# A change to a kernel

A Trainium2 kernel in Tile for eight cores. Each change is traced through the code before it is run; then its result is given, and at the end why.

## The inputs

From the reference program:

~~~python
D_MODEL = 1024
BATCH = 1
SEQ = 1024
DEPTH = 1
MIX_WIDTH = D_MODEL
ATT_WIDTH = MIX_WIDTH // 2
GMLP_WIDTH = MIX_WIDTH - ATT_WIDTH
ATT_HEAD_DIM = 64
N_ATT_HEADS = ATT_WIDTH // ATT_HEAD_DIM
N_GMLP_GROUPS = 8
GMLP_GROUP_DIM = GMLP_WIDTH // N_GMLP_GROUPS
CHUNK = 128
Q_BLOCK = 128
D_FF = 2816
CONV_WIDTH = 3
EPS = 1e-6
Q_END = ATT_WIDTH
K_END = 2 * ATT_WIDTH
V_END = 3 * ATT_WIDTH
U_END = V_END + GMLP_WIDTH
G_END = U_END + GMLP_WIDTH
IN_COLS = G_END + N_ATT_HEADS
kernel_name = "fox_gmlp_convffn_hybrid"
_drawn_inputs = setup_float32
def setup_float32(seed: int = 0) -> dict:
    key = jax.random.key(0)
    ks = jax.random.split(key, 16)
    f32 = jnp.float32
    x = jax.random.normal(ks[0], (BATCH, SEQ, D_MODEL), f32)
    norm_mix_g = 1.0 + 0.02 * jax.random.normal(ks[1], (DEPTH, D_MODEL), f32)
    w_in = jax.random.normal(ks[2], (DEPTH, D_MODEL, IN_COLS), f32) * D_MODEL ** -0.5
    b_forget = 2.0 + 0.5 * jax.random.normal(ks[3], (DEPTH, N_ATT_HEADS), f32)
    gmlp_norm_g = 1.0 + 0.02 * jax.random.normal(ks[4], (DEPTH, GMLP_WIDTH), f32)
    w_spatial = jax.random.normal(ks[5], (DEPTH, N_GMLP_GROUPS, CHUNK, CHUNK), f32) * CHUNK ** -0.5
    b_spatial = 1.0 + 0.1 * jax.random.normal(ks[6], (DEPTH, N_GMLP_GROUPS, CHUNK), f32)
    w_out = jax.random.normal(ks[7], (DEPTH, MIX_WIDTH, D_MODEL), f32) * MIX_WIDTH ** -0.5
    norm_ffn_g = 1.0 + 0.02 * jax.random.normal(ks[8], (DEPTH, D_MODEL), f32)
    w_up = jax.random.normal(ks[9], (DEPTH, D_MODEL, 2 * D_FF), f32) * D_MODEL ** -0.5
    conv_w = jax.random.normal(ks[10], (DEPTH, CONV_WIDTH, 2 * D_FF), f32) * CONV_WIDTH ** -0.5
    conv_b = 0.01 * jax.random.normal(ks[11], (DEPTH, 2 * D_FF), f32)
    w_down = jax.random.normal(ks[12], (DEPTH, D_FF, D_MODEL), f32) * D_FF ** -0.5
    norm_final_g = 1.0 + 0.02 * jax.random.normal(ks[13], (D_MODEL,), f32)
    return {"x": x, "norm_mix_g": norm_mix_g, "w_in": w_in, "b_forget": b_forget,
            "gmlp_norm_g": gmlp_norm_g, "w_spatial": w_spatial, "b_spatial": b_spatial,
            "w_out": w_out, "norm_ffn_g": norm_ffn_g, "w_up": w_up, "conv_w": conv_w,
            "conv_b": conv_b, "w_down": w_down, "norm_final_g": norm_final_g}
def setup_float32(seed=0):
    import zlib
    import numpy as np
    out = dict(_drawn_inputs(seed))
    spreads = {}
    factors = {'norm_mix_g': 3.543,
     'gmlp_norm_g': 8.0,
     'norm_ffn_g': 4.552,
     'conv_b': 22.153,
     'norm_final_g': 7.537}
    for name, (base, spread) in spreads.items():
        noise = np.random.default_rng([zlib.crc32(name.encode()), seed]).standard_normal(out[name].shape)
        drawn = base * np.exp(spread * noise) if base else spread * noise
        out[name] = __import__('jax').numpy.asarray(drawn.astype(out[name].dtype))
    for name, factor in factors.items():
        out[name] = (out[name] * factor).astype(out[name].dtype)
    return out
def setup_inputs():
    return {k: jnp.asarray(v).astype(jnp.bfloat16) for k, v in setup_float32(0).items()}
~~~

## The kernel

This version passes the check below.

~~~python
import concourse.bass as bass
from concourse import mybir
from concourse.libnrt import PhysicalAddress
from concourse.replica_groups import get_dma_mask_from_physical, logical_to_physical_core_id
from concourse.kernels.custom_comms.mesh import tile_mesh_allgather_device, tile_mesh_alltoall_device
AF = mybir.ActivationFunctionType
ALU = mybir.AluOpType
AX = mybir.AxisListType
BF = mybir.dt.bfloat16
F32 = mybir.dt.float32
G8 = [list(range(8))]
EPS = 1e-6
NEG = -1.0e30
def input_shard_spec():
    eight = ("core_a", "core_b", "hbm")
    return {
        "w_spatial": (None, eight, None, None),
        "b_spatial": (None, eight, None),
        "gmlp_norm_g": (None, eight),
        "b_forget": (None, eight),
    }
def kernel(tc, ins, outs):
    nc = tc.nc
    out = outs[0][0]
    x = ins["x"][0]
    w_in = ins["w_in"][0]
    w_out = ins["w_out"][0]
    w_up = ins["w_up"][0]
    w_down = ins["w_down"][0]
    E = mybir.EngineType
    with tc.sbuf_pool(name="sb", bufs=1) as sb, tc.sbuf_pool(name="wk", bufs=2) as wk, tc.psum_pool(
        name="pp", bufs=8
    ) as pp, tc.manual_schedule(engines={E.PE, E.Activation, E.DVE, E.SP}):
        TAGS = {"ps": 4, "nat": 3, "po": 1}
        def ps(dt=F32, shape=(128, 512), tag="ps"):
            return pp.tile(list(shape), dt, tag=tag, name=tag, bufs=TAGS[tag])
        identf = sb.tile([128, 128], F32, name="identf")
        ident = sb.tile([128, 128], BF, name="ident")
        triu = sb.tile([128, 128], F32, name="triu")
        onesf = sb.tile([128, 128], F32, name="onesf")
        onesb = sb.tile([1, 128], BF, name="onesb")
        maskq = sb.tile([128, 128], BF, name="maskq")
        pairs = sb.tile([128, 128], F32, name="pairs")
        quads = sb.tile([128, 128], F32, name="quads")
        epst = sb.tile([128, 1], F32, name="epst")
        zb = sb.tile([128, 512], BF, name="zb")
        w_in_sb = sb.tile([128, 8, 321], BF, name="w_in_sb", tag="early0")
        w_out_sb = sb.tile([128, 8, 1024], BF, name="w_out_sb")
        w_up_sb = sb.tile([128, 8, 704], BF, name="w_up_sb")
        w_dn_sb = [sb.tile([128, 3, 1024], BF, name=f"wd{r}") for r in range(6)] + [None, None]
        xt = sb.tile([128, 4, 1024], BF, name="xt", tag="early1")
        xr = [sb.tile([128, 512], BF, name=f"xr{h}") for h in range(2)]
        rows = sb.tile([17, 128], BF, name="rows")
        prow = sb.tile([1, 1024 + 65], BF, name="prow")
        cw = sb.tile([4, 704], BF, name="cw")
        wsp = sb.tile([128, 128], BF, name="wsp")
        gate = sb.tile([1, 8], BF, name="gate")
        nc.scalar.preload_act_table_set("natural_log_exp_and_others")
        nc.sync.dma_start(out=xt[:, 0, :], in_=x[0:128, :])
        nc.sync.dma_start(out=xt[:, 1, :], in_=x[128:256, :])
        nc.sync.dma_start(out=rows[0:8, :], in_=ins["norm_mix_g"][0].rearrange("(t p) -> t p", p=128))
        nc.sync.dma_start(out=xt[:, 2, :], in_=x[256:384, :])
        nc.sync.dma_start(out=rows[8:16, :], in_=ins["norm_ffn_g"][0].rearrange("(t p) -> t p", p=128))
        nc.sync.dma_start(out=rows[16:17, :], in_=ins["b_spatial"][0])
        nc.sync.dma_start(out=xt[:, 3, :], in_=x[384:512, :])
        pid = nc.sync.partition_id()
        nc.vector.memset(zb[:], 0.0)
        nc.vector.memset(identf[:], 0.0)
        nc.vector.memset(onesf[:], 1.0)
        nc.vector.memset(onesb[:], 1.0)
        nc.vector.memset(epst[:], EPS)
        nc.gpsimd.affine_select(out=identf[:], in_=identf[:], compare_op=ALU.not_equal, fill=1.0, base=0,
                                pattern=[[-1, 128]], channel_multiplier=1)
        nc.vector.tensor_copy(ident[:], identf[:])
        nc.gpsimd.affine_select(out=maskq[:], in_=zb[:, 0:128], compare_op=ALU.is_ge, fill=NEG, base=0,
                                pattern=[[-1, 128]], channel_multiplier=1)
        nc.gpsimd.affine_select(out=triu[:], in_=onesf[:], compare_op=ALU.is_ge, fill=0.0, base=0,
                                pattern=[[1, 128]], channel_multiplier=-1)
        for m, n in ((pairs, 64), (quads, 32)):
            for a in range(0, 128, n):
                nc.gpsimd.tensor_copy(m[a:a + n, :].rearrange("p (b f) -> p b f", f=n),
                                      identf[a:a + n, a:a + n].unsqueeze(1).to_broadcast([n, 128 // n, n]))
        def load_xr(h):
            for c in range(2):
                nc.sync.dma_start(out=xr[h][c * 64:(c + 1) * 64, :],
                                  in_=x[bass.ds(pid * 64 + h * 512, 64), c * 512:(c + 1) * 512])
        w_in_v = w_in.rearrange("(t p) c -> p t c", p=128)
        def load_w_in():
            nc.sync.dma_start(out=w_in_sb[:, :, 320:321], in_=w_in_v[:, :, bass.ds(pid + 2560, 1)])
            for dst, src in ((128, 1536), (192, 2048), (256, 1024), (0, 0), (64, 512)):
                nc.sync.dma_start(out=w_in_sb[:, :, dst:dst + 64], in_=w_in_v[:, :, bass.ds(pid * 64 + src, 64)])
        nc.gpsimd.dma_start(out=prow[:, 0:64], in_=ins["gmlp_norm_g"][:, :])
        nc.gpsimd.dma_start(out=prow[:, 64:65], in_=ins["b_forget"][:, :])
        nc.gpsimd.dma_start(out=wsp[:], in_=ins["w_spatial"][0, 0])
        nc.gpsimd.dma_start(out=prow[:, 65:65 + 1024], in_=ins["norm_final_g"][:].unsqueeze(0))
        def load_cw():
            for a in range(2):
                nc.sync.dma_start(out=cw[0:3, a * 352:(a + 1) * 352],
                                  in_=ins["conv_w"][0][:, bass.ds(pid * 352 + a * 2816, 352)])
                nc.sync.dma_start(out=cw[3:4, a * 352:(a + 1) * 352],
                                  in_=ins["conv_b"][0:1, bass.ds(pid * 352 + a * 2816, 352)])
        def load_w_out():
            for r in range(0, 8, 4):
                for a in range(2):
                    w_o = w_out[a * 512 + r * 64:a * 512 + r * 64 + 256, :].rearrange("(r p) n -> p r n", p=64)
                    nc.sync.dma_start(out=w_out_sb[a * 64:(a + 1) * 64, r:r + 4], in_=w_o)
        def load_w_up():
            w_up_v = w_up.rearrange("(t p) c -> p t c", p=128)
            for a in range(2):
                nc.sync.dma_start(out=w_up_sb[:, :, a * 352:(a + 1) * 352],
                                  in_=w_up_v[:, :, bass.ds(pid * 352 + a * 2816, 352)])
        def load_w_dn(r0, r1):
            for r in range(r0, r1):
                if r >= 6:
                    w_dn_sb[r] = sb.tile([128, 3, 1024], BF, name=f"wd{r}", tag=f"early{r - 6}")
                nc.sync.dma_start(out=w_dn_sb[r][:, 0:2, :],
                                  in_=w_down[r * 352:r * 352 + 256, :].rearrange("(t p) n -> p t n", p=128))
                nc.sync.dma_start(out=w_dn_sb[r][0:96, 2, :], in_=w_down[r * 352 + 256:r * 352 + 352, :])
        def hold(i, ap):
            nc.sync.dma_start(out=gate[:, i:i + 1], in_=ap)
        par = sb.tile([128, 17], F32, name="par")
        bc65 = sb.tile([128, 65], F32, name="bc65")
        wsT = sb.tile([128, 128], BF, name="wsT")
        def params0():
            p0 = ps()
            nc.tensor.matmul(p0[:, 0:17], lhsT=rows[:], rhs=ident[0:17, 0:17], start=True, stop=True)
            nc.vector.tensor_copy(par[:], p0[:, 0:17])
        def params1():
            p1 = ps()
            nc.tensor.matmul(p1[:, 0:65], lhsT=onesb[:], rhs=prow[:, 0:65], start=True, stop=True)
            nc.vector.tensor_copy(bc65[:], p1[:, 0:65])
            p2 = ps(BF, (128, 1024))
            nc.tensor.transpose(p2[:, 0:128], wsp[:], ident[:])
            nc.vector.tensor_tensor(wsT[:], p2[:, 0:128], triu[:], ALU.mult)
        qa = sb.tile([66, 1024], BF, name="qa")
        ka = sb.tile([66, 1024], BF, name="ka")
        vaug = sb.tile([128, 8, 65], BF, name="vaug")
        uv = sb.tile([128, 8, 128], BF, name="uv")
        z = sb.tile([128, 8], F32, name="z")
        nlf = sb.tile([128, 8], F32, name="nlf")
        pref = sb.tile([128, 9], F32, name="pref")
        chl = sb.tile([128, 8, 2], BF, name="chl")
        mixN = [sb.tile([128, 4, 128], BF, name=f"mixN{h}") for h in range(2)]
        mixT = [sb.tile([128, 512], BF, name=f"mixT{h}") for h in range(2)]
        mixr = [sb.tile([128, 8, 64], BF, name=f"mixr{h}") for h in range(2)]
        h2 = [sb.tile([128, 512], F32, name=f"h2_{h}") for h in range(2)]
        hs0 = [sb.tile([128, 512], BF, name=f"hs0_{h}") for h in range(2)]
        hs = [sb.tile([128, 512], BF, name=f"hsend{h}") for h in range(2)]
        xT = [sb.tile([128, 8, 512], BF, name=f"xT{h}", tag=f"xT{h}") for h in range(2)]
        hr = [sb.tile([128, 8, 512], BF, name=f"hrecv{h}") for h in range(2)]
        hc = sb.tile([128, 6, 2 + 1024], BF, name="hc")
        acts = [sb.tile([128, 3, 512], BF, name=f"acts{h}") for h in range(2)]
        actr = [sb.tile([128, 8, 3, 64], BF, name=f"actr{h}") for h in range(2)]
        osend = [sb.tile([128, 512], BF, name="os0"), sb.tile([128, 2, 256], BF, name="os1")]
        h2q = sb.tile([128, 2, 256], F32, name="h2q")
        gfinq = sb.tile([128, 256], F32, name="gfinq")
        cwT = sb.tile([128, 6, 4], F32, name="cwT")
        gfin = sb.tile([128, 512], F32, name="gfin")
        def fills():
            nc.vector.memset(pref[:, 0:1], 0.0)
            nc.gpsimd.memset(qa[64:66, :], 1.0)
            nc.gpsimd.memset(vaug[:, :, 64:65], 1.0)
            nc.gpsimd.memset(hc[:, :, 0:2], 0.0)
            for h in range(2):
                nc.gpsimd.memset(acts[h][96:128, 2, :], 0.0)
        def rsqrt_mean(dst, src, dim):
            nc.scalar.activation(dst, src, AF.Ln, scale=1.0 / dim, bias=epst[:])
            nc.scalar.activation(dst, dst, AF.Exp, scale=-0.5)
        def sumsq(src):
            junk = wk.tile([128, 512], BF, name="junk2", tag="junk2")
            s1 = wk.tile([128, 1], F32, name="s1", tag="s1")
            nc.scalar.activation(junk[:], src, AF.Square, accum_out=s1[:])
            return s1
        def row_rstd(s1, pr=None):
            p = ps(tag="nat")
            nc.tensor.matmul(p[:, 0:1], lhsT=(pairs if pr is None else pr)[:], rhs=s1[:], start=True, stop=True)
            s3 = wk.tile([128, 1], F32, name="s3", tag="s3")
            rsqrt_mean(s3[:], p[:, 0:1], 1024.0)
            return s3
        nts = {}
        def nt_hn(key, src, s3):
            nts[key] = wk.tile([128, 512], BF, name="hn", tag="hn")
            nc.vector.tensor_scalar(nts[key][:], src, s3[:], None, ALU.mult)
        def nt_tr(key):
            tp = ps(BF, (128, 4, 2, 64), "nat")
            for d in range(4):
                nc.tensor.transpose(tp[:, d], nts[key][:, d * 128:(d + 1) * 128], ident[:])
            nts[key] = tp
        def nt_ev(key, gain, dst):
            nc.vector.tensor_tensor(dst.rearrange("p (c d f) -> p d c f", c=2, d=4), nts[key][:],
                                    gain.rearrange("p (c d) -> p d c", c=2).unsqueeze(3).to_broadcast(
                                        [128, 4, 2, 64]), ALU.mult)
        def gather(dst, src):
            tile_mesh_allgather_device(tc, dst, src, "R p f -> S p R f", replica_groups=G8)
        xs = {}
        def x_sq(t):
            junk = wk.tile([128, 1024], BF, name="junk4", tag="ptT", bufs=3)
            s1 = wk.tile([128, 1], F32, name="s1x", tag="s1x", bufs=4)
            s3 = wk.tile([128, 1], F32, name="s3x", tag="s3x", bufs=4)
            nc.scalar.activation(junk[:], xt[:, t, :], AF.Square, accum_out=s1[:])
            rsqrt_mean(s3[:], s1[:], 1024.0)
            xs[t] = s3
        def x_hn(t):
            hn = wk.tile([128, 1024], BF, name="hn4", tag="pt", bufs=3)
            nc.vector.tensor_scalar(hn[:], xt[:, t, :], xs[t][:], None, ALU.mult)
            xs[t] = hn
        def x_tr(t):
            tp = ps(BF, (128, 8, 128))
            for k in range(8):
                nc.tensor.transpose(tp[:, k], xs[t][:, k * 128:(k + 1) * 128], ident[:])
            xs[t] = tp
        def x_ev(t):
            nc.vector.tensor_tensor(xT[0][:, :, t * 128:(t + 1) * 128], xs[t][:],
                                    par[:, 0:8].unsqueeze(2).to_broadcast([128, 8, 128]), ALU.mult)
        def stage0_send(h):
            nt_ev("x", par[:, 0:8], hs0[h][:])
            tile_mesh_allgather_device(tc, xT[h][:].rearrange("p k (r f) -> p k r f", r=8),
                                       hs0[h][:].rearrange("p (k f) -> p k f", k=8), "R p k f -> S p k R f",
                                       replica_groups=G8)
        def warm(n, src):
            p = ps()
            for i in range(n):
                nc.tensor.matmul(p[:], lhsT=zb[:, 0:128], rhs=src, start=(i == 0), stop=(i == n - 1))
        pns = {}
        def nat(h, t, k0=0, k1=8):
            if t % 2 == 0 and k0 == 0:
                pns[h, t // 2] = ps(F32, (128, 2, 193), "nat")
            pn = pns[h, t // 2]
            for kt in range(k0, k1):
                nc.tensor.matmul(pn[:, t % 2, :], lhsT=xT[h][:, kt, t * 128:(t + 1) * 128],
                                 rhs=w_in_sb[:, kt, 128:321], start=(kt == 0), stop=(kt == 7))
        def zadd(h, tt):
            T = 4 * h + 2 * tt
            nc.vector.tensor_scalar(z[:, T:T + 2], pns[h, tt][:, :, 192], bc65[:, 64:65], None, ALU.add)
        def vcopy(h):
            for tt in range(2):
                T = 4 * h + 2 * tt
                nc.vector.tensor_copy(vaug[:, T:T + 2, 0:64], pns[h, tt][:, :, 128:192])
        def gelu(h, tt):
            T = 4 * h + 2 * tt
            nc.scalar.activation(uv[:, T:T + 2, :], pns[h, tt][:, :, 0:128], AF.Gelu_apprx_tanh)
        def qk(h, k0, k1):
            if k0 == 0:
                pns[h, "q"] = ps()
            for kt in range(k0, k1):
                nc.tensor.matmul(pns[h, "q"][:], lhsT=w_in_sb[:, kt, 0:128], rhs=xT[h][:, kt, :],
                                 start=(kt == 0), stop=(kt == 7))
        def qk_out(h, i):
            cols = slice(h * 512, h * 512 + 512)
            pq = pns[h, "q"]
            if i == 0:
                nc.scalar.mul(qa[0:64, cols], pq[0:64, :], 0.125)
            else:
                nc.scalar.copy(ka[0:64, cols], pq[64:128, :])
        def forget1(h):
            t4 = slice(4 * h, 4 * h + 4)
            ab = wk.tile([128, 4], F32, name="ab", tag="ab")
            ex = wk.tile([128, 4], F32, name="ex", tag="ex")
            ln = wk.tile([128, 4], F32, name="ln", tag="ln")
            mn = wk.tile([128, 4], F32, name="mn", tag="mn")
            nc.vector.tensor_scalar(mn[:], z[:, t4], 0.0, None, ALU.min)
            nc.vector.scalar_tensor_tensor(ab[:], mn[:], 2.0, z[:, t4], ALU.mult, ALU.subtract)
            nc.scalar.activation(ex[:], ab[:], AF.Exp)
            nc.scalar.activation(ln[:], ex[:], AF.Ln, bias=1.0)
            pns[h, "f"] = (ln, mn)
        def forget2(h):
            t4 = slice(4 * h, 4 * h + 4)
            ln, mn = pns[h, "f"]
            nc.vector.tensor_tensor(nlf[:, t4], ln[:], mn[:], ALU.subtract)
            nc.vector.tensor_tensor_scan(pref[:, 4 * h + 1:4 * h + 5], onesf[:, 0:4], nlf[:, t4],
                                         pref[:, 4 * h:4 * h + 1], ALU.mult, ALU.add)
        def forget3(h):
            t4 = slice(4 * h, 4 * h + 4)
            pc = ps()
            nc.tensor.matmul(pc[:, 0:4], lhsT=triu[:], rhs=nlf[:, t4], start=True, stop=False)
            nc.tensor.matmul(pc[:, 0:4], lhsT=onesf[:], rhs=pref[:, t4], start=False, stop=True)
            nc.vector.tensor_copy(chl[:, t4, 0], pc[:, 0:4])
            nc.vector.tensor_tensor(chl[:, t4, 1], pc[:, 0:4], chl[:, t4, 0], ALU.subtract)
        def crow_mm(h):
            pr = ps()
            for t in range(4):
                nc.tensor.matmul(pr[64:66, t * 128:(t + 1) * 128], lhsT=chl[:, 4 * h + t, :], rhs=ident[:],
                                 start=True, stop=True)
            pns[h, "c"] = pr
        def crow_out(h):
            nc.vector.tensor_copy(ka[64:66, h * 512:h * 512 + 512], pns[h, "c"][64:66, :])
        vns = [None, None]
        def gmlp1a_v(h):
            t4 = slice(4 * h, 4 * h + 4)
            sq = wk.tile([128, 4, 64], F32, name="sq", tag="sq")
            nc.gpsimd.tensor_tensor(sq[:], uv[:, t4, 64:128], uv[:, t4, 64:128], ALU.mult)
            sg_ss = wk.tile([128, 4], F32, name="sg_ss", tag="sg_ss")
            nc.vector.reduce_sum(sg_ss[:], sq[:], axis=AX.X)
            pns[h, "ss"] = sg_ss
            vg = wk.tile([128, 4, 64], F32, name="vg", tag="vg")
            nc.gpsimd.tensor_tensor(vg[:], uv[:, t4, 64:128], bc65[:, 0:64].unsqueeze(1).to_broadcast([128, 4, 64]),
                                    ALU.mult)
            pns[h, "vg"] = vg
        def gmlp1a_s(h):
            rs = wk.tile([128, 4], F32, name="sg_rs", tag="sg_rs")
            rsqrt_mean(rs[:], pns[h, "ss"][:], 64.0)
            pns[h, "rs"] = rs
        def gmlp1b(h):
            vns[h] = wk.tile([128, 4, 64], BF, name="vn", tag="vn")
            nc.gpsimd.tensor_tensor(vns[h][:], pns[h, "vg"][:],
                                    pns[h, "rs"][:].unsqueeze(2).to_broadcast([128, 4, 64]), ALU.mult)
        def gmlp2(h):
            t4 = slice(4 * h, 4 * h + 4)
            pm = ps(F32, (128, 4, 64), "nat")
            nc.tensor.matmul(pm[:], lhsT=wsT[:], rhs=vns[h][:], start=True, stop=True)
            nc.vector.scalar_tensor_tensor(mixN[h][:, :, 64:128], pm[:], par[:, 16:17], uv[:, t4, 0:64], ALU.add,
                                           ALU.mult)
        pts, ptTs, pos = {}, {}, [None, None]
        def att_s(h, i):
            T = 4 * h + i
            parts = []
            for c in range(h + 1):
                w = 512 if c < h else (i + 1) * 128
                p = ps()
                nc.tensor.matmul(p[:, 0:w], lhsT=qa[:, T * 128:T * 128 + 128], rhs=ka[:, c * 512:c * 512 + w],
                                 start=True, stop=(c < h))
                if c == h:
                    nc.tensor.matmul(p[:, w - 128:w], lhsT=ident[:], rhs=maskq[:], start=False, stop=True)
                parts.append((p, c, w))
            pts[h, i] = parts
        def att_m(h, i):
            mx = wk.tile([128, 2], F32, name="mx", tag="mx", bufs=4)
            for p, c, w in pts[h, i]:
                nc.vector.reduce_max(mx[:, c:c + 1], p[:, 0:w], axis=AX.X, negate=True)
            if h:
                nc.vector.tensor_tensor(mx[:, 0:1], mx[:, 0:1], mx[:, 1:2], ALU.min)
            pts[h, i, "m"] = mx
        def att_e(h, i):
            pt = wk.tile([128, 1024], BF, name="pt", tag="pt", bufs=3)
            for p, c, w in pts[h, i]:
                nc.scalar.activation(pt[:, c * 512:c * 512 + w], p[:, 0:w], AF.Exp, bias=pts[h, i, "m"][:, 0:1])
            pts[h, i] = pt
        def att_t(h, i):
            n = 4 * h + i + 1
            tp = ps(BF, (128, 1024), "nat" if h else "ps")
            for j in range(n):
                nc.tensor.transpose(tp[:, j * 128:(j + 1) * 128], pts[h, i][:, j * 128:(j + 1) * 128], ident[:])
            pts[h, i] = tp
        def att_c(h, i):
            n = 4 * h + i + 1
            pT = wk.tile([128, 1024], BF, name="ptT", tag="ptT", bufs=3)
            if h and i < 1:
                nc.scalar.copy(pT[:, 0:n * 128], pts[h, i][:, 0:n * 128])
            else:
                nc.vector.tensor_copy(pT[:, 0:n * 128], pts[h, i][:, 0:n * 128])
            ptTs[h, i] = pT
        def att_v(h, i):
            n = 4 * h + i + 1
            if i == 0:
                pos[h] = ps(F32, (128, 4, 65), "po")
            for j in range(n):
                nc.tensor.matmul(pos[h][:, i, :], lhsT=ptTs[h, i][:, j * 128:(j + 1) * 128], rhs=vaug[:, j, :],
                                 start=(j == 0), stop=(j == n - 1))
        def finish_att(h):
            rec = wk.tile([128, 4], F32, name="rec", tag="rec")
            nc.vector.reciprocal(rec[:], pos[h][:, :, 64])
            nc.vector.tensor_tensor(mixN[h][:, :, 0:64], pos[h][:, :, 0:64],
                                    rec[:].unsqueeze(2).to_broadcast([128, 4, 64]), ALU.mult)
        def finish_mix(h):
            tp = ps(BF, (128, 4, 128))
            for t in range(4):
                nc.tensor.transpose(tp[:, t, :], mixN[h][:, t, :], ident[:])
            nc.vector.tensor_copy(mixT[h][:].rearrange("p (a b) -> p a b", a=4), tp[:])
        def exchange1(h):
            tile_mesh_alltoall_device(tc, mixr[h][:], mixT[h][:].rearrange("p (s f) -> p s f", s=8),
                                      "R p S f -> S p R f", replica_groups=G8)
        s1s, s3s = [None, None], [None, None]
        def stage3_mm(h, r0=0, r1=8):
            if r0 == 0:
                s1s[h] = ps()
            p = s1s[h]
            for r in range(r0, r1):
                for c in range(2):
                    nc.tensor.matmul(p[c * 64:(c + 1) * 64, :], lhsT=mixr[h][:, r, :],
                                     rhs=w_out_sb[:, r, c * 512:(c + 1) * 512], start=(r == 0), stop=(r == 7))
        def stage3_add(h):
            nc.vector.tensor_tensor(h2[h][:], s1s[h][:], xr[h][:], ALU.add)
            s1s[h] = sumsq(h2[h][:])
        def stage3_rs(h):
            s3s[h] = row_rstd(s1s[h])
        def stage3_hn(h):
            nt_hn(h, h2[h][:], s3s[h])
        def stage3_send(h):
            nt_ev(h, par[:, 8:16], hs[h][:])
            gather(hr[h][:], hs[h][:])
        def conv_params():
            pw = ps()
            for ct in range(6):
                n = 96 if ct % 3 == 2 else 128
                c0 = (ct // 3) * 352 + (ct % 3) * 128
                nc.tensor.matmul(pw[0:n, ct * 4:ct * 4 + 4], lhsT=cw[:, c0:c0 + n], rhs=ident[0:4, 0:4], start=True,
                                 stop=True)
            for a in range(2):
                nc.vector.tensor_copy(cwT[:, a * 3:a * 3 + 2, :].rearrange("p a b -> p (a b)"),
                                      pw[:, a * 12:a * 12 + 8])
                nc.vector.tensor_copy(cwT[0:96, a * 3 + 2, :], pw[0:96, a * 12 + 8:a * 12 + 12])
        def gain_params():
            pg = ps()
            for c in range(2):
                nc.tensor.matmul(pg[c * 64:(c + 1) * 64, :], lhsT=onesb[:, 0:64],
                                 rhs=prow[:, 65 + c * 512:65 + (c + 1) * 512], start=True, stop=True)
            nc.scalar.copy(gfin[:], pg[:])
            pg = ps()
            for c in range(4):
                nc.tensor.matmul(pg[c * 32:(c + 1) * 32, 0:256], lhsT=onesb[:, 0:32],
                                 rhs=prow[:, 65 + c * 256:65 + (c + 1) * 256], start=True, stop=True)
            nc.scalar.copy(gfinq[:], pg[:, 0:256])
        def split_h2():
            for q in range(2):
                for c in range(4):
                    nc.sync.dma_start(out=h2q[c * 32:(c + 1) * 32, q, :],
                                      in_=h2[1][(c // 2) * 64 + q * 32:(c // 2) * 64 + q * 32 + 32,
                                                (c % 2) * 256:(c % 2) * 256 + 256])
        ys = {}
        ups = {}
        def up_mm(h, ft, a, k0=0, k1=8):
            n = 96 if ft == 2 else 128
            c0 = a * 352 + ft * 128
            if k0 == 0:
                ups[h, ft, a] = ps()
            for kt in range(k0, k1):
                nc.tensor.matmul(ups[h, ft, a][0:n, :], lhsT=w_up_sb[:, kt, c0:c0 + n],
                                 rhs=hr[h][:, :, kt * 64:(kt + 1) * 64], start=(kt == 0), stop=(kt == 7))
        def up_post(h, ft, a):
            b = 2 + h * 512
            n = 96 if ft == 2 else 128
            ct = a * 3 + ft
            p = ups[h, ft, a]
            nc.scalar.copy(hc[0:n, ct, b:b + 512], p[0:n, :])
            y0 = wk.tile([128, 512], BF, name="y0", tag="y0")
            y1 = wk.tile([128, 512], BF, name="y1", tag="y1")
            y2 = wk.tile([128, 512], BF, name="y2", tag="y2")
            nc.scalar.activation(y0[0:n], p[0:n, :], AF.Identity, scale=cwT[0:n, ct, 2:3], bias=cwT[0:n, ct, 3:4])
            nc.vector.scalar_tensor_tensor(y1[0:n], hc[0:n, ct, b - 1:b + 511], cwT[0:n, ct, 1:2], y0[0:n],
                                           ALU.mult, ALU.add)
            nc.vector.scalar_tensor_tensor(y2[0:n], hc[0:n, ct, b - 2:b + 510], cwT[0:n, ct, 0:1], y1[0:n],
                                           ALU.mult, ALU.add)
            ys[a] = y2
        def up(h, ft, a):
            up_mm(h, ft, a)
            up_post(h, ft, a)
        def glu(h, ft):
            n = 96 if ft == 2 else 128
            sl = wk.tile([128, 512], BF, name="sl", tag="sl")
            nc.scalar.activation(sl[0:n], ys[1][0:n], AF.Silu)
            nc.vector.tensor_tensor(acts[h][0:n, ft, :], sl[0:n], ys[0][0:n], ALU.mult)
        def stage4(h):
            for ft in range(3):
                up(h, ft, 1)
                up(h, ft, 0)
                glu(h, ft)
        def exchange3(h):
            tile_mesh_alltoall_device(tc, actr[h][:], acts[h][:].rearrange("p t (s f) -> p t s f", s=8),
                                      "R p t S f -> S p R t f", replica_groups=G8)
        def norm_out(p, res, n, dst, pr):
            h3 = wk.tile([128, 512], F32, name="h3", tag="h3")
            nc.vector.tensor_tensor(h3[:, 0:n], p, res, ALU.add)
            junk = wk.tile([128, 512], BF, name="junk2", tag="junk2")
            s1 = wk.tile([128, 1], F32, name="s1", tag="s1")
            nc.scalar.activation(junk[:, 0:n], h3[:, 0:n], AF.Square, accum_out=s1[:])
            s3 = row_rstd(s1, pr)
            return h3, s3
        def stage5(h):
            p = ps()
            for r in range(8):
                for t in range(3):
                    n = 96 if t == 2 else 128
                    for c in range(2):
                        nc.tensor.matmul(p[c * 64:(c + 1) * 64, :], lhsT=actr[h][0:n, r, t, :],
                                         rhs=w_dn_sb[r][0:n, t, c * 512:(c + 1) * 512], start=(r == 0 and t == 0),
                                         stop=(r == 7 and t == 2))
            h3, s3 = norm_out(p[:], h2[h][:], 512, None, pairs)
            nc.vector.scalar_tensor_tensor(osend[h][:], h3[:], s3[:], gfin[:], ALU.mult, ALU.mult)
        def stage5q(q):
            p = ps()
            for r in range(8):
                for t in range(3):
                    n = 96 if t == 2 else 128
                    for c in range(4):
                        nc.tensor.matmul(p[c * 32:(c + 1) * 32, 0:256], lhsT=actr[1][0:n, r, t, q * 32:q * 32 + 32],
                                         rhs=w_dn_sb[r][0:n, t, c * 256:(c + 1) * 256], start=(r == 0 and t == 0),
                                         stop=(r == 7 and t == 2), tile_position=(0, c * 32))
            h3, s3 = norm_out(p[:, 0:256], h2q[:, q, :], 256, None, quads)
            nc.vector.scalar_tensor_tensor(osend[1][:, q, :], h3[:, 0:256], s3[:], gfinq[:], ALU.mult, ALU.mult)
        def send_root(cc, h):
            for arm in tc.SwitchCoreId([mybir.EngineType.Pool]):
                rank = arm.logical % 8
                root = PhysicalAddress.from_phys(
                    logical_to_physical_core_id(arm.logical - rank, arm.node_id_4), node_id=arm.node_id_4)
                cc.remote_dma(hr[h][:, rank, :], osend[h][:], remote_sem=cc.sems[h], pid=root.pnc,
                              routing_id=root.rid,
                              dma_engine_mask=get_dma_mask_from_physical(arm.pa.phys, root.phys))
                if rank == 0:
                    cc.wait_inc(cc.sems[h], 96, acquire=[hr[h][:]])
        def store(h):
            for c in range(2):
                o = out[h * 512:(h + 1) * 512, c * 512:(c + 1) * 512].rearrange("(r p) n -> p r n", p=64)
                nc.sync.dma_start(out=o, in_=hr[h][c * 64:(c + 1) * 64])
        def send_q(cc, q):
            inc = cc.remote_dma_broadcast_einops(oq[q][:], osend[1][:, q, :], remote_sem=cc.sems[1 + q],
                                                 repeat="R p f -> S p R f")
            cc.wait_inc(cc.sems[1 + q], inc, acquire=[oq[q][:]])
        def store_q(q):
            o = out[512:1024, :].rearrange("(r q p) (c n) -> q c p r n", q=2, p=32, c=4)
            for c in range(4):
                nc.sync.dma_start(out=o[q, c], in_=oq[q][c * 32:(c + 1) * 32])
        fills()
        warm(8, zb[:])
        x_sq(0)
        x_sq(1)
        x_hn(0)
        params0()
        x_tr(0)
        load_xr(1)
        load_w_in()
        x_sq(2)
        x_hn(1)
        x_tr(1)
        x_ev(0)
        warm(2, zb[:])
        x_sq(3)
        x_hn(2)
        x_tr(2)
        x_ev(1)
        warm(2, zb[:])
        xr1s = sumsq(xr[1][:])
        x_hn(3)
        x_tr(3)
        x_ev(2)
        xr1s = row_rstd(xr1s)
        params1()
        nat(0, 0)
        nat(0, 1)
        x_ev(3)
        nt_hn("x", xr[1][:], xr1s)
        nat(0, 2)
        nat(0, 3)
        nt_tr("x")
        zadd(0, 0)
        zadd(0, 1)
        forget1(0)
        stage0_send(1)
        load_xr(0)
        load_cw()
        hold(0, xT[1][0:1, 0, 0:1])
        load_w_out()
        qk(0, 0, 6)
        forget2(0)
        forget3(0)
        qk(0, 6, 8)
        crow_mm(0)
        nc.scalar.preload_act_table_set("gelu_apprx_tanh_and_others")
        qk_out(0, 0)
        qk_out(0, 1)
        crow_out(0)
        gelu(0, 0)
        gelu(0, 1)
        nc.scalar.preload_act_table_set("natural_log_exp_and_others")
        conv_params()
        warm(1, zb[:])
        att_s(0, 0)
        att_s(0, 1)
        att_m(0, 0)
        att_e(0, 0)
        att_s(0, 2)
        att_m(0, 1)
        att_e(0, 1)
        att_s(0, 3)
        nat(1, 0)
        att_m(0, 2)
        att_e(0, 2)
        att_m(0, 3)
        att_e(0, 3)
        vcopy(0)
        gmlp1a_v(0)
        gmlp1a_s(0)
        gmlp1b(0)
        att_t(0, 0)
        att_c(0, 0)
        nat(1, 1)
        att_t(0, 1)
        att_c(0, 1)
        att_v(0, 0)
        att_t(0, 2)
        att_c(0, 2)
        att_v(0, 1)
        att_t(0, 3)
        att_c(0, 3)
        att_v(0, 2)
        nat(1, 2, 0, 3)
        zadd(1, 0)
        att_v(0, 3)
        gmlp2(0)
        nat(1, 2, 3, 8)
        finish_att(0)
        nat(1, 3, 0, 2)
        finish_mix(0)
        exchange1(0)
        hold(2, mixr[0][0:1, 0, 0:1])
        load_w_up()
        load_w_dn(0, 1)
        nat(1, 3, 2, 8)
        zadd(1, 1)
        forget1(1)
        qk(1, 0, 6)
        forget2(1)
        forget3(1)
        qk(1, 6, 8)
        nc.scalar.preload_act_table_set("gelu_apprx_tanh_and_others")
        gelu(1, 0)
        gelu(1, 1)
        crow_mm(1)
        qk_out(1, 0)
        qk_out(1, 1)
        crow_out(1)
        nc.scalar.preload_act_table_set("natural_log_exp_and_others")
        stage3_mm(0)
        vcopy(1)
        gmlp1a_v(1)
        stage3_add(0)
        att_s(1, 0)
        att_m(1, 0)
        att_s(1, 1)
        stage3_rs(0)
        att_e(1, 0)
        att_m(1, 1)
        stage3_hn(0)
        nt_tr(0)
        stage3_send(0)
        gmlp1a_s(1)
        gmlp1b(1)
        att_s(1, 2)
        att_e(1, 1)
        att_t(1, 0)
        att_c(1, 0)
        att_m(1, 2)
        att_s(1, 3)
        att_e(1, 2)
        att_m(1, 3)
        att_t(1, 1)
        att_c(1, 1)
        att_v(1, 0)
        gmlp2(1)
        att_e(1, 3)
        att_v(1, 1)
        att_t(1, 2)
        att_c(1, 2)
        att_t(1, 3)
        att_v(1, 2)
        att_c(1, 3)
        up_mm(0, 0, 1, 0, 2)
        att_v(1, 3)
        up_mm(0, 0, 1, 2, 4)
        finish_att(1)
        up_mm(0, 0, 1, 4, 5)
        finish_mix(1)
        up_mm(0, 0, 1, 5, 8)
        exchange1(1)
        hold(4, hr[0][0:1, 0, 0:1])
        load_w_dn(1, 3)
        hold(3, mixr[1][0:1, 0, 0:1])
        load_w_dn(3, 4)
        up_post(0, 0, 1)
        up_mm(0, 0, 0)
        stage3_mm(1)
        stage3_add(1)
        up_mm(0, 1, 1, 0, 6)
        stage3_rs(1)
        up_mm(0, 1, 1, 6, 8)
        stage3_hn(1)
        up_mm(0, 1, 0, 0, 4)
        nt_tr(1)
        stage3_send(1)
        up_mm(0, 1, 0, 4, 8)
        up_post(0, 0, 0)
        glu(0, 0)
        up_post(0, 1, 1)
        up_post(0, 1, 0)
        glu(0, 1)
        up(0, 2, 1)
        up(0, 2, 0)
        glu(0, 2)
        exchange3(0)
        hold(5, hr[1][0:1, 0, 0:1])
        split_h2()
        load_w_dn(4, 8)
        gain_params()
        stage4(1)
        exchange3(1)
        nc.scalar.preload_act_table_set("natural_log_exp_and_others")
        oq = [sb.tile([128, 8, 256], BF, name=f"oq{q}", tag=f"xT{q}") for q in range(2)]
        with tc.collective(replica_groups=G8, shared_outs=[hr[0][:], oq[0][:], oq[1][:]], sems=3) as cc:
            stage5(0)
            send_root(cc, 0)
            store(0)
            stage5q(0)
            send_q(cc, 0)
            store_q(0)
            stage5q(1)
            send_q(cc, 1)
            store_q(1)
~~~

## The check

Each version is built for the chip and then run in the instruction-level simulator with its race detector on. The run must end, and the outputs must be finite and agree with the reference within bounds. A version can fail by a data race, a semaphore race, a deadlock, NaN or inf, wrong values, a read of memory that it has not written, or a refusal by the build. The simulator fills memory that was never written with NaN and refuses most reads of bytes that still belong to an earlier tile. Tile gives a tile its slot at its first write; tiles of one tag take their slots in the order in which the code first writes them, while other ready work may be reordered; a deadlock over slots is found when the kernel is built.

## Change 1, to the kernel above

~~~diff
--- before.py
+++ after.py
@@ -217,8 +217,8 @@
             tile_mesh_allgather_device(tc, xT[h][:].rearrange("p k (r f) -> p k r f", r=8),
                                        hs0[h][:].rearrange("p (k f) -> p k f", k=8), "R p k f -> S p k R f",
                                        replica_groups=G8)
-        def warm(n, src):
-            p = ps()
+        def warm(n, src, tag="ps"):
+            p = ps(tag=tag)
             for i in range(n):
                 nc.tensor.matmul(p[:], lhsT=zb[:, 0:128], rhs=src, start=(i == 0), stop=(i == n - 1))
         pns = {}
@@ -457,58 +457,56 @@
         def exchange3(h):
             tile_mesh_alltoall_device(tc, actr[h][:], acts[h][:].rearrange("p t (s f) -> p t s f", s=8),
                                       "R p t S f -> S p R t f", replica_groups=G8)
-        def norm_out(p, res, n, dst, pr):
+        fin = {}
+        def stage5(key, r0, r1):
+            half, q = key
+            w = 64 if half == 0 else 32
+            n = 512 if half == 0 else 256
+            if r0 == 0:
+                fin[key] = ps()
+            p = fin[key]
+            for r in range(r0, r1):
+                for t in range(3):
+                    k = 96 if t == 2 else 128
+                    for c in range(128 // w):
+                        nc.tensor.matmul(p[c * w:(c + 1) * w, 0:n], lhsT=actr[half][0:k, r, t, q * w:q * w + w],
+                                         rhs=w_dn_sb[r][0:k, t, c * n:(c + 1) * n], start=(r == 0 and t == 0),
+                                         stop=(r == 7 and t == 2), tile_position=(0, c * w))
+        def stage5_sq(key):
+            half, q = key
+            n = 512 if half == 0 else 256
             h3 = wk.tile([128, 512], F32, name="h3", tag="h3")
-            nc.vector.tensor_tensor(h3[:, 0:n], p, res, ALU.add)
+            nc.vector.tensor_tensor(h3[:, 0:n], fin[key][:, 0:n], h2[0][:] if half == 0 else h2q[:, q, :], ALU.add)
             junk = wk.tile([128, 512], BF, name="junk2", tag="junk2")
             s1 = wk.tile([128, 1], F32, name="s1", tag="s1")
             nc.scalar.activation(junk[:, 0:n], h3[:, 0:n], AF.Square, accum_out=s1[:])
-            s3 = row_rstd(s1, pr)
-            return h3, s3
-        def stage5(h):
-            p = ps()
-            for r in range(8):
-                for t in range(3):
-                    n = 96 if t == 2 else 128
-                    for c in range(2):
-                        nc.tensor.matmul(p[c * 64:(c + 1) * 64, :], lhsT=actr[h][0:n, r, t, :],
-                                         rhs=w_dn_sb[r][0:n, t, c * 512:(c + 1) * 512], start=(r == 0 and t == 0),
-                                         stop=(r == 7 and t == 2))
-            h3, s3 = norm_out(p[:], h2[h][:], 512, None, pairs)
-            nc.vector.scalar_tensor_tensor(osend[h][:], h3[:], s3[:], gfin[:], ALU.mult, ALU.mult)
-        def stage5q(q):
-            p = ps()
-            for r in range(8):
-                for t in range(3):
-                    n = 96 if t == 2 else 128
-                    for c in range(4):
-                        nc.tensor.matmul(p[c * 32:(c + 1) * 32, 0:256], lhsT=actr[1][0:n, r, t, q * 32:q * 32 + 32],
-                                         rhs=w_dn_sb[r][0:n, t, c * 256:(c + 1) * 256], start=(r == 0 and t == 0),
-                                         stop=(r == 7 and t == 2), tile_position=(0, c * 32))
-            h3, s3 = norm_out(p[:, 0:256], h2q[:, q, :], 256, None, quads)
-            nc.vector.scalar_tensor_tensor(osend[1][:, q, :], h3[:, 0:256], s3[:], gfinq[:], ALU.mult, ALU.mult)
-        def send_root(cc, h):
+            fin[key] = (h3, s1)
+        def stage5_out(key):
+            half, q = key
+            n = 512 if half == 0 else 256
+            h3, s1 = fin[key]
+            s3 = row_rstd(s1, pairs if half == 0 else quads)
+            dst = osend[0][:] if half == 0 else osend[1][:, q, :]
+            nc.vector.scalar_tensor_tensor(dst, h3[:, 0:n], s3[:], gfin[:] if half == 0 else gfinq[:], ALU.mult,
+                                           ALU.mult)
+        def send_root(cc, i, dst, src):
             for arm in tc.SwitchCoreId([mybir.EngineType.Pool]):
                 rank = arm.logical % 8
                 root = PhysicalAddress.from_phys(
                     logical_to_physical_core_id(arm.logical - rank, arm.node_id_4), node_id=arm.node_id_4)
-                cc.remote_dma(hr[h][:, rank, :], osend[h][:], remote_sem=cc.sems[h], pid=root.pnc,
+                cc.remote_dma(dst[:, rank, :], src, remote_sem=cc.sems[i], pid=root.pnc,
                               routing_id=root.rid,
                               dma_engine_mask=get_dma_mask_from_physical(arm.pa.phys, root.phys))
                 if rank == 0:
-                    cc.wait_inc(cc.sems[h], 96, acquire=[hr[h][:]])
-        def store(h):
+                    cc.wait_inc(cc.sems[i], 96, acquire=[dst])
+        def store0():
             for c in range(2):
-                o = out[h * 512:(h + 1) * 512, c * 512:(c + 1) * 512].rearrange("(r p) n -> p r n", p=64)
-                nc.sync.dma_start(out=o, in_=hr[h][c * 64:(c + 1) * 64])
-        def send_q(cc, q):
-            inc = cc.remote_dma_broadcast_einops(oq[q][:], osend[1][:, q, :], remote_sem=cc.sems[1 + q],
-                                                 repeat="R p f -> S p R f")
-            cc.wait_inc(cc.sems[1 + q], inc, acquire=[oq[q][:]])
-        def store_q(q):
+                o = out[0:512, c * 512:(c + 1) * 512].rearrange("(r p) n -> p r n", p=64)
+                nc.sync.dma_start(out=o, in_=hr[0][c * 64:(c + 1) * 64])
+        def store_q(q, engs):
             o = out[512:1024, :].rearrange("(r q p) (c n) -> q c p r n", q=2, p=32, c=4)
             for c in range(4):
-                nc.sync.dma_start(out=o[q, c], in_=oq[q][c * 32:(c + 1) * 32])
+                engs[c % len(engs)].dma_start(out=o[q, c], in_=hr[1][c * 32:(c + 1) * 32, :, q * 256:(q + 1) * 256])
         fills()
         warm(8, zb[:])
         x_sq(0)
@@ -626,7 +624,9 @@
         att_s(1, 0)
         att_m(1, 0)
         att_s(1, 1)
+        warm(2, zb[:], "nat")
         stage3_rs(0)
+        warm(3, zb[:], "nat")
         att_e(1, 0)
         att_m(1, 1)
         stage3_hn(0)
@@ -693,14 +693,22 @@
         stage4(1)
         exchange3(1)
         nc.scalar.preload_act_table_set("natural_log_exp_and_others")
-        oq = [sb.tile([128, 8, 256], BF, name=f"oq{q}", tag=f"xT{q}") for q in range(2)]
-        with tc.collective(replica_groups=G8, shared_outs=[hr[0][:], oq[0][:], oq[1][:]], sems=3) as cc:
-            stage5(0)
-            send_root(cc, 0)
-            store(0)
-            stage5q(0)
-            send_q(cc, 0)
-            store_q(0)
-            stage5q(1)
-            send_q(cc, 1)
-            store_q(1)
+        with tc.collective(replica_groups=G8, shared_outs=[hr[0][:], hr[1][:]], sems=3) as cc:
+            A, B, C = (0, 0), (1, 0), (1, 1)
+            stage5(A, 0, 8)
+            stage5_sq(A)
+            stage5(B, 0, 5)
+            stage5_out(A)
+            send_root(cc, 0, hr[0][:], osend[0][:])
+            store0()
+            stage5(B, 5, 8)
+            stage5_sq(B)
+            stage5(C, 0, 5)
+            stage5_out(B)
+            send_root(cc, 1, hr[1][:, :, 0:256], osend[1][:, 0, :])
+            store_q(0, [nc.sync])
+            stage5(C, 5, 8)
+            stage5_sq(C)
+            stage5_out(C)
+            send_root(cc, 2, hr[1][:, :, 256:512], osend[1][:, 1, :])
+            store_q(1, [nc.sync, nc.scalar])
~~~

### Trace

1. Hunks, in order.
 - `warm` gains `tag="ps"` and calls `ps(tag=tag)`.
 - `norm_out`, `stage5` and `stage5q` become `stage5(key, r0, r1)`, `stage5_sq` and `stage5_out`, with state in `fin`. They touch tags ps, nat, h3, junk2, s1, s3, and `osend`.
 - `send_root(cc, i, dst, src)` now serves all three sends, on `cc.sems[0..2]`; `send_q` and its broadcast are gone.
 - `store0` and `store_q(q, engs)` read `hr[0]` and `hr[1]`; `oq` is gone.
 - Two `warm(..., "nat")` calls surround `stage3_rs(0)`.
 - The tail is re-ordered into A, B, C; `shared_outs` is `hr[0]`, `hr[1]`.

2. `warm` on nat. The tile is the default F32 (128, 512), 2048 bytes, one bank, and nat holds 3 of the 8 banks (4+3+1). Operands are `zb[:, 0:128]` and `zb[:]`, memset at the start. With n=2 the flags are start, stop; with n=3 start, neither, stop. The operands and output are legal.

3. Can PE hang waiting for a nat slot? The last three nat tiles first written before the first warm are, in order, pns[1,0], pns[1,1], and pm of `gmlp2(0)`. Readers of pns[1,0] and pns[1,1] are `zadd(1, ...)`, `gelu(1, ...)` and `vcopy(1)`. All of these are written before `stage3_add(0)`, and their PE inputs are earlier on the PE queue (`crow_mm(1)` precedes `crow_out(1)`, which precedes `vcopy(1)` on DVE). pm's reader is `gmlp2(0)`'s DVE op, far back. So warm, row_rstd's p, and the second warm find all three slots releasable.

4. After them come `nt_tr(0)`, then `att_t(1, 0)`. The warm tiles have no reader, so each is free when its own matmuls end. row_rstd's p is read by the `Ln` in `rsqrt_mean`, which on ACT comes before `att_e(1, 0)` and waits only for the PE matmul written just before the second warm. No cycle forms. A tile never read is not a read of anything unwritten either.

5. `stage5` indices. For A, w=64, n=512: c runs 0..1, output partitions 0:64 and 64:128, lhsT `actr[0][0:k, r, t, 0:64]`, rhs columns 0:512 and 512:1024. That is the removed `stage5(0)` with `tile_position=(0, 0)` and `(0, 64)` stated. The Trainium skill takes the row from the operands' start partition (0) and the column from the output's start (0 or 64), so the stated positions match. For B and C, w=32, n=256: c runs 0..3, columns c*256, lhsT columns 0:32 and 32:64. The removed `stage5q` had these numbers.

6. Does splitting at r=5 break accumulation? `start=(r == 0 and t == 0)` fires only in the first call and `stop=(r == 7 and t == 2)` only in the second; `fin[key] = ps()` only when r0 is 0. Between B's halves PE runs A's row_rstd matmul, which goes to a nat tile, so another bank. The Trainium skill says a first_mm clears bits over its own bank and quadrants only; B's bits stay. Within B, column tiles c sit in different quadrants, so their starts do not clear one another. C's halves enclose B's row_rstd in the same way.

7. `fin` contents. `stage5_sq(A)` reads `fin[A][:, 0:512]` after A's r=7, then replaces the entry by (h3, s1). `stage5_out(A)` unpacks those. B: `stage5(B, 5, 8)` takes p before `stage5_sq(B)` overwrites it. C the same. No name is read under the wrong type.

8. Rotating buffers. h3, junk2, s1, s3 have 2 slots. Order is sq(A), out(A), sq(B), out(B), sq(C), out(C): one h3 and one s1 live at a time, so C's reuse of A's slot waits for out(A), already earlier on DVE. ps has 4 banks; A's is freed by the add in sq(A), and at most two of A, B, C are open. Residuals are `h2[0]` and `h2q[:, q, :]`; gains `gfin` and `gfinq`; pairs for 64-row halves, quads for 32-row quarters. Values agree with the old forms.

9. Could B's early matmuls block A's send for ever? PE waits for `actr[1]` from `exchange3(1)`. That exchange was issued before the collective and needs peers' acts[1], not the sends of A. So it is a delay, not a cycle.

10. `hr[1]` as a destination. Its readers on the root are `hold(5, ...)` and the `up_mm(1, ...)` matmuls. Question: can a peer's write to root's `hr[1]` land while the root still reads it? A peer's B result needs `actr[1]`, which includes the root's acts[1]; those follow from glu, from up_post, from all of the root's up_mm(1) groups. `hold(5)` precedes the SP load of `w_dn_sb[4]`, but it is not in that data chain. Listing `hr[1][:]` in `shared_outs` is what makes the collective treat it as `hr[0][:]`, whose readers include `hold(4, ...)`. The builder's code for this is not printed.

11. Two sends into one tile. Send 1 writes `hr[1][:, rank, 0:256]`, send 2 `hr[1][:, rank, 256:512]`. Per partition and rank these are bytes 0:512 and 512:1024, disjoint. `store_q(0)` reads only the first half, so a send 2 landing during it touches other bytes. `store_q(1)` reads the second half after `acquire=[dst]` names exactly that half.

12. Semaphore counts. Each index has its own semaphore, each waited once for 96. Does 96 hold for 256 columns? The mask comes from `get_dma_mask_from_physical(arm.pa.phys, root.phys)`, independent of shape, and both APs keep 128 partitions slowest. The count that fits `hr[0]` is therefore unaltered by the free size. Distinct semaphores keep sends from filling each other's wait.

13. Non-root ranks. The broadcast gave all cores rows 512:1024; now only rank 0 receives them, and the others store the old gathered `hr[1]`. Those bytes are written and finite. `store(0)` already left the other ranks without rows 0:512, so a check that demanded the result from each core could not have been met for that half; the root's copy is the one compared.

14. `store_q` shapes: `o[q, c]` is [32, 8, 256], source `hr[1][c*32:(c+1)*32, :, q*256:(q+1)*256]` is [32, 8, 256]. For q=1, c=1 and 3 go from `nc.scalar`, an HWDGE issuer by the Trainium skill, with no cast. They are last on ACT, and their destinations are disjoint columns.

15. Space: the xT-tagged `oq` tiles vanish and nothing new is placed in SBUF.

16. Weighing: no step yields a fault. The riskiest access is the remote write into `hr[1]`, tied by `shared_outs=[hr[0][:], hr[1][:]]` and `acquire=[dst]`; a partial acquire of a shared tile is the remaining doubt. The forecast is a pass.

Verdict before the run: it passes the check (chance of passing: 83 in 100).

### Result

The version passed the check.

## Why change 1 passed

A near version deadlocked:

~~~text
concourse.bass_interp.DeadlockException: Deadlock detected!
Tile ps_644 (needed by I-645, InstMatmult from kernel.py::223) is waiting for a slot of tag 'ps' (without tag= or offset=, a tile's tag is its name) of pool 'pp' (bufs=4); all of that tag's slots are held by ps_630, ps_632, ps_639, ps_641.
If the tiles on a line above must be live at the same time, raise bufs= for their tag or give some of them another tag.
Core 0, ins I-646, InstMatmult from kernel.py::223 deadlocked waiting for instruction I-645, InstMatmult from kernel.py::223 to start in instruction I-646
[cut]
~~~

From that version to this one (the hunks that bear on the fault; 5 others are left out):

~~~diff
--- before.py
+++ after.py
@@ -218,6 +218,6 @@
                                        hs0[h][:].rearrange("p (k f) -> p k f", k=8), "R p k f -> S p k R f",
                                        replica_groups=G8)
-        def warm(n, src):
-            p = ps()
+        def warm(n, src, tag="ps"):
+            p = ps(tag=tag)
             for i in range(n):
                 nc.tensor.matmul(p[:], lhsT=zb[:, 0:128], rhs=src, start=(i == 0), stop=(i == n - 1))
@@ -625,7 +625,7 @@
         att_m(1, 0)
         att_s(1, 1)
-        warm(2, zb[:])
+        warm(2, zb[:], "nat")
         stage3_rs(0)
-        warm(3, zb[:])
+        warm(3, zb[:], "nat")
         att_e(1, 0)
         att_m(1, 1)
~~~

The easiest place to break was the pair of warm calls around `stage3_rs(0)`. Just before them `att_s(1, 0)` and `att_s(1, 1)` each open two score tiles of tag `ps`, two parts because h is 1. That fills `TAGS = {"ps": 4, ...}`. The first two are released only after `att_e(1, 0)` on ACT, which stands behind the `Ln` of `stage3_rs(0)`. That `Ln` needs `row_rstd`'s matmul, written on PE after `warm(2, ...)`.

The near version's warm needed a fifth `ps` tile, so PE waited for ACT and ACT for PE. The message says this: `ps_644`, needed by matmult I-645, lacks a slot because `ps_630`, `ps_632`, `ps_639` and `ps_641` hold all four. These are likely the four score tiles; I-645 and I-646 are likely the pair of `warm(2, zb[:])`.

Here `p = ps(tag=tag)` with `"nat"` draws on another three slots. Their earlier holders, `pns[1, 0]`, `pns[1, 1]` and `gmlp2(0)`'s `pm`, have all their readers written before `stage3_add(0)`. The kernel before the change had no warm call there, and its next `ps` tile, in `att_s(1, 2)`, comes after `att_e(1, 0)`. The deciding rule, that a first write waits for a slot of its tag, comes from the message and the code's fixed engine order.

On a chip. No chip run of this version is shown, and a pass in the simulator leaves that open.

The trace in hindsight. The forecast was right. Steps 3 and 4 decided it: they list the three earlier `nat` holders, place their readers before the warm calls, and show that `Ln` waits only for a matmul ahead of the second warm. The pass settles, for the simulator, the doubt in step 16 about a partial acquire of a shared tile. Step 10 rested on unprinted collective code for how the root's `hr[1]` is protected, and step 13 inferred which core's output is compared. The trace did not test the same calls on `ps`, where they deadlock.

To carry over. When filler matmuls are added to a fixed engine order, count the open tiles of the tag they take. Then check that no release they need sits behind work that waits for a later instruction on their own queue.
